# A change to a kernel

A Trainium2 kernel in raw Bass. Each change is traced through the code before it is run; then its result is given, and at the end why.

## The inputs

From the reference program:

~~~python
D_MODEL = 1024
BATCH = 1
SEQ = 128
DEPTH = 2
DEC_BATCH = 1
DEC_SEQ = 256
PAST_LEN = 128
GRID_W = 64
MOD_CHUNKS = 6
EPS = 1e-6
POOL_WIDTH = D_MODEL // 2
POOL_GROUPS = 4
POOL_GROUP_W = POOL_WIDTH // POOL_GROUPS
POOL_WINDOWS = (2, 4, 8, 16)
N_Q_HEADS = 8
N_KV_HEADS = 2
GQA_GROUP = N_Q_HEADS // N_KV_HEADS
HEAD_DIM = 64
ATTN_WIDTH = N_Q_HEADS * HEAD_DIM
KV_WIDTH = N_KV_HEADS * HEAD_DIM
WINDOW = 128
BLOCK = 128
ROPE_BASE = 10000.0
ATTN_SCALE = HEAD_DIM ** -0.5
SSD_HEADS = 16
SSD_HEADDIM = 64
SSD_INNER = SSD_HEADS * SSD_HEADDIM
SSD_GROUPS = 2
HEADS_PER_GROUP = SSD_HEADS // SSD_GROUPS
D_STATE = 128
CONV_W = 5
CHUNK = 128
CONV_CH = SSD_INNER + 2 * SSD_GROUPS * D_STATE
N_BRANCH = 3
D_FF = 4 * D_MODEL
IN_SIZES = (POOL_WIDTH, ATTN_WIDTH, KV_WIDTH, KV_WIDTH, SSD_INNER, CONV_CH, 2 * SSD_HEADS, N_BRANCH * D_MODEL)
IN_COLS = sum(IN_SIZES)
kernel_name = "hybrid_pool_swa_ssd_prefix_dit_step"
~~~

The reference program's inputs, by name, type and shape:

~~~text
x_prompt: float32 [1, 128, 1024]
x_sample: float32 [1, 256, 1024]
cache_k: float32 [1, 2, 128, 2, 64]
cache_v: float32 [1, 2, 128, 2, 64]
state_ssd: float32 [1, 2, 2, 16, 64, 128]
c: float32 [1, 1024]
c_ctx: float32 [1024]
w_mod: float32 [2, 1024, 6144]
b_mod: float32 [2, 6144]
norm1_g: float32 [2, 1024]
norm2_g: float32 [2, 1024]
w_in: float32 [2, 1024, 6944]
pool_w: float32 [2, 4, 128, 128]
pool_scale: float32 [2, 512]
w_pool_o: float32 [2, 512, 1024]
q_norm_g: float32 [2, 64]
k_norm_g: float32 [2, 64]
attn_sink: float32 [2, 8]
w_attn_o: float32 [2, 512, 1024]
conv_w: float32 [2, 5, 1536]
conv_b: float32 [2, 1536]
dt_bias: float32 [2, 2, 16]
a_log: float32 [2, 2, 16]
d_skip: float32 [2, 16]
ssd_norm_g: float32 [2, 1024]
w_ssd_o: float32 [2, 1024, 1024]
w_out: float32 [2, 1024, 1024]
w_mlp1: float32 [2, 1024, 4096]
w_mlp2: float32 [2, 4096, 1024]
~~~

## The kernel

This version passes the check below. Parts that the changes do not touch are left out, as marked.

~~~python
from contextlib import ExitStack
import numpy as np
import concourse.bass as bass
from concourse import mybir
F32 = mybir.dt.float32
F32R = mybir.dt.float32r
ALU = mybir.AluOpType
ACT = mybir.ActivationFunctionType
AX_X = mybir.AxisListType.X
P = 128
D = 1024
KT = D // P
DEPTH = 2
CTX = 128
LAT = 256
T = CTX + LAT
TT = T // P
# ... lines 18 to 27 left out
INNER = 1024
# ... lines 29 to 37 left out
CVW = CTX + 2 + LAT
PPW = 8 + CTX + 8 + LAT + 8
SEG = ((0, CTX), (CTX, T))
STEPS_OF = {"mod1": 1, "mod2": 1, "kvd": 3, "q": 3, "z": 3}
POOL_FILL = (("gpa", 4), ("gpb", 4), ("poa", 2), ("pob", 2))
# ... lines 43 to 60 stand in the diff
        fill = [u for name, n in POOL_FILL + SSD_FILL for u in run(l, name, n)]
        out.append(fill[0])
        for i in range(12):
            out.append(fill[i + 1])
# ... lines 65 to 71 stand in the diff
    return out
ORDER = unit_order()
UNIT = {u: n for n, u in enumerate(ORDER)}
SUMMED = 6
RAW = 8
# ... lines 77 to 79 left out
for _n, (_l, _name, _i) in enumerate(ORDER):
# ... lines 81 to 85 left out
SPLIT_AT = {u: n for n, u in enumerate(SPLIT)}
# ... lines 87 to 112 left out
        elif name in ("poa", "pob", "aoa", "aob"):
# ... lines 114 to 168 left out
def backbone_step(nc, consts, x_prompt, x_sample, cache_k, cache_v, state_ssd, c, c_ctx, w_mod, b_mod, norm1_g,
# ... lines 170 to 192 left out
    with ExitStack() as ctx:
        def sb(name, shape, dt=F32):
            return ctx.enter_context(nc.sbuf_tensor(name, shape, dt))
# ... lines 196 to 198 left out
        def sem(name):
            return ctx.enter_context(nc.semaphore(name))
# ... lines 201 to 203 left out
        xT = sb("xT", [P, KT, T])
# ... lines 205 to 207 left out
        (ahi_all, ahi), (alo_all, alo) = rows_of("ahi"), rows_of("alo")
# ... lines 209 to 215 left out
        xbuf = sb("xbuf", [P, TT, INNER])
# ... lines 217 to 221 left out
        tb = sb("tb", [P, 4, 392])
# ... lines 223 to 228 left out
        modcs = sb("modc", [P, DEPTH, 48, 2])
        coefs = sb("coef", [P, DEPTH, 2, KT, 2])
# ... lines 231 to 234 left out
        bank = [ctx.enter_context(nc.psum_tensor(f"bank{i}", [P, 512], F32)) for i in range(4)]
        seg_ps = ctx.enter_context(nc.psum_tensor("seg_ps", [P, 2, 512], F32))
        y_ps = ctx.enter_context(nc.psum_tensor("y_ps", [P, 2, 512], F32))
        aux = y_ps[:, 1, :]
        ybank = y_ps[:, 0, :]
# ... lines 240 to 242 left out
        ident, upper, lower, ones = const("ident"), const("upper"), const("lower"), const("ones")
# ... lines 244 to 270 left out
        mtmp = tb[:, 2, 0:T]
# ... lines 272 to 276 left out
        adt_slots = tb[:].rearrange("p a b -> p (a b)")[:, 0:6 * P]
        acs_part = tb[:].rearrange("p a b -> p (a b)")[:, 784:784 + 6 * P]
        spread = blo_low[:].rearrange("p k t -> p (k t)")[:, 0:8 * P].rearrange("p (b h i) -> p b h i", b=2, h=4)
        ytmp = tb[:].rearrange("p a b -> p (a b)")[:, 0:512]
# ... lines 281 to 295 left out
        const_loaded, x_loaded, param_loaded, column_loaded = (sem("const_loaded"), sem("x_loaded"), sem("param_loaded"),
                                                               sem("column_loaded"))
        tri_ready, ctrans, csil_ready, c4_ready = (sem("tri_ready"), sem("ctrans"), sem("csil_ready"),
                                                              sem("c4_ready"))
        xtrans, pads_zeroed = sem("xtrans"), sem("pads_zeroed")
# ... lines 301 to 307 stand in the diff
        qkT_done, qkT_ready = sem("qkT_done"), sem("qkT_ready")
        scores_ready, nbias_ready, probs_exp, sexp_ready, probs_ready = (sem("scores_ready"), sem("nbias_ready"),
                                                            sem("probs_exp"), sem("sexp_ready"), sem("probs_ready"))
        sadd_ready = sem("sadd_ready")
        pT_done, pT_ready, pv_done, attn_hi, attn_ready = (sem("pT_done"), sem("pT_ready"), sem("pv_done"),
# ... lines 313 to 338 left out
        kv_out, out_staged, out_stored, ytm_done = sem("kv_out"), sem("out_staged"), sem("out_stored"), sem("ytm_done")
# ... lines 340 to 371 left out
        def tm_cols(i):
            return slice(i * P, (i + 1) * P)
        CV = ((0, P), (CTX + 2, CTX + 2 + P), (CTX + 2 + P, CVW))
        @block.sync
        def _(sp):
            sp.dma_start(cst[:], consts).then_inc(const_loaded, 16)
            sp.dma_start(crow[0:8, :], c_ctx.rearrange("(r p) -> r p", p=P)).then_inc(const_loaded, 16)
            sp.dma_start(crow[8:16, :], c.rearrange("b (r p) -> (b r) p", p=P)).then_inc(const_loaded, 16)
            sp.dma_start(xbuf[:, 0, :], x_prompt.rearrange("b s d -> (b s) d")).then_inc(x_loaded, 16)
            sp.dma_start(xbuf[:, 1:3, :], x_sample.rearrange("b (t s) d -> s (b t) d", s=P)).then_inc(x_loaded, 16)
            def issue(l, name, i, src, width):
                u = UNIT[l, name, i]
                nk = src.shape[0] // P
                if u >= RAW:
                    sp.wait_ge(gemm_step, STEP_ENDS[u - RAW])
# ... lines 387 to 392 left out
            def mod(l, name, i):
                wide(l, name, i, w_mod_r, l * D + (i % 4) * 256, (i // 4 + (4 if name == "mod2" else 0)) * 512)
            def columns_in(l):
                if l:
                    sp.wait_ge(pcol_ready, l)
                for dst, src in ((rows_a[0:60, :], convw_r[l * 60:l * 60 + 60, :]),
# ... lines 399 to 404 left out
                    sp.dma_start(dst, src).then_inc(column_loaded, 16)
            def params_in(l):
                if l:
                    sp.wait_ge(ssd_ready, l * KT)
                for dst, src in ((pw[:], pool_w_r[l * 512:l * 512 + 512, :].rearrange("(g p) d -> p g d", p=P)),
                                 (kvc[:, 0, :], cache_k_r[l * P:l * P + P, :]),
                                 (kvc[:, 1, :], cache_v_r[l * P:l * P + P, :]),
                                 (qg, q_norm_g[l:l + 1, :].to_broadcast([P, 64])),
                                 (kg, k_norm_g[l:l + 1, :].to_broadcast([P, 64])),
                                 (sink, attn_sink[l:l + 1, :].to_broadcast([P, 8])),
                                 (dtb, dtb_r[l:l + 1, :].to_broadcast([P, 32])),
                                 (alog, alog_r[l:l + 1, :].to_broadcast([P, 32])),
                                 (dskip, d_skip[l:l + 1, :].to_broadcast([P, 16]))):
                    sp.dma_start(dst, src).then_inc(param_loaded, 16)
            columns_in(0)
            for i in range(16):
# ... lines 421 to 427 stand in the diff
                        mod(0, "mod2", n)
                for kq in range(4):
                    u = UNIT[l, "kvd", kq]
                    sp.wait_ge(gemm_step, STEP_ENDS[u - RAW])
                    dst = raw[u % RAW].rearrange("p (k n) -> p k n", k=2)
                    src = w_in_r[l * D + kq * 256:l * D + kq * 256 + 256, :].rearrange("(k p) n -> p k n", p=P)
                    sp.dma_start(dst[:, :, 0:256], src[:, :, C_K:C_K + 256]).then_inc(raw_loaded[u % RAW], 16)
                    sp.dma_start(dst[:, :, 256:KVD_COLS], src[:, :, C_DT:C_DT + 32]).then_inc(raw_loaded[u % RAW], 16)
# ... lines 436 to 445 left out
                def load_states(g):
                    for e in range(2):
                        a = (l * 2 + e) * 1024 + g * 512
                        sp.dma_start(stage[:, 1 + e, :].rearrange("p (k n) -> p k n", k=4),
                                     state_r[a:a + 512, :].rearrange("(k p) n -> p k n", p=P)).then_inc(state_loaded, 16)
                def store_states(g):
                    for e in range(2):
                        sp.wait_ge(state_staged, (l * 2 + g) * 2 + e + 1)
                        a = (l * 2 + e) * 1024 + g * 512
                        sp.dma_start(new_state_r[a:a + 512, :].rearrange("(k p) n -> p k n", p=P),
# ... lines 456 to 458 left out
                for r, (load, name, i) in enumerate(rounds):
                    load(name, i)
                    first_mod2("round", r - 1)
                    if r == 0:
                        sp.wait_ge(qkn_ready, l + 1)
                        sp.dma_start(new_k_r[l * P:l * P + P, :], qk[:, 0, 512:640]).then_inc(kv_out, 16)
                        sp.dma_start(new_v_r[l * P:l * P + P, :], val[:, 0, :]).then_inc(kv_out, 16)
                for name, n in SSD_FILL:
                    for i in range(name == "gaa", n):
                        (gate_unit if name in GATES else out_unit)(name, i)
                    if name == "gaa":
                        sp.wait_ge(pmix_done, l * 4 + 4)
                        sp.wait_ge(conv_ready, l * 12 + 12)
                        load_states(0)
                    if name == "aob":
                        store_states(0)
                        sp.wait_ge(state_out, (l * 2 + 1) * 32)
# ... lines 476 to 483 left out
                    for b in range(4):
                        for kh in range(2):
                            tall(l, name, 2 * b + kh, w, l * D + kh * 512, b * 256)
                later = []
# ... lines 488 to 494 stand in the diff
                    q, b, kh = j // 16, (j % 8) // 2, j % 2
                    if j % 16 < 8:
                        tall(l, "mlp", j, w_m1_r, l * D + kh * 512, q * 1024 + b * 256)
                    else:
                        tall(l, "mlp", j, w_m2_r, l * DFF + q * 1024 + kh * 512, b * 256)
                    for n in NEXT_MOD.get(j, ()) if later else ():
# ... lines 501 to 510 stand in the diff
            nc.tensor.transpose(aux[:, 0:16], crow, ident[0:16, 0:16]).then_inc(ctrans, 1)
            pe.wait_ge(x_loaded, 32)
            for k in range(KT):
                if k >= 4:
                    pe.wait_ge(x_mlp, k - 3)
                for t in range(TT):
                    last = nc.tensor.transpose(bank[k % 4][:, tm_cols(t)], xbuf[:, t, tm_cols(k)], ident)
                last.then_inc(xtrans, 1)
            pe.wait_ge(x_mlp, KT)
# ... lines 520 to 522 left out
            for l in range(DEPTH):
                def claim(tile):
# ... lines 525 to 528 left out
                    return bank[b]
# ... lines 530 to 532 left out
                def gemm_cm(name, i, hi, lo, k0, first, last, cols=T):
                    uh, ul = (w.rearrange("p (k n) -> p k n", k=4) for w in halves(UNIT[l, name, i]))
                    for m in range(2):
                        tile = (l, name, 2 * i + m if first and last else i - i % 2 + m)
                        dst = (claim(tile) if first else bank[BANKS[tile][0]])[:, 0:cols]
                        for k in range(4):
                            nc.tensor.matmul(dst, uh[:, k, tm_cols(m)], hi[k0 + k], start=first and k == 0, stop=False)
                            nc.tensor.matmul(dst, uh[:, k, tm_cols(m)], lo[k0 + k], start=False, stop=False)
# ... lines 541 to 554 left out
                def gemm_mod(of, name, i):
# ... lines 556 to 563 left out
                    for k in range(2):
                        a = 60 * (2 * kq + k) + 28 - 4 * n
                        at = 32 * ((2 * kq + k) % 4)
                        ins = nc.tensor.matmul(dst[at:at + 32, :], c4[:, a:a + 32], w[:, k, :], start=i < 2,
                                               stop=i >= (14 if name == "mod1" else 30), skip_group_check=True)
                    ins.then_inc(gemm_step, 1)
                def mod_columns(of, part):
                    n, at = ((4, 384), (8, 416))[part]
                    pe.wait_ge(modrow_ready, of * 2 + part + 1)
                    for j in range(4):
                        ins = nc.tensor.matmul(aux[:, at + 2 * n * j:at + 2 * n * (j + 1)], modrow[:, tm_cols(j)],
                                               comb[:, 0:2 * n], start=True, stop=True, skip_group_check=True)
                    ins.then_inc(modcol_done, 1)
                def row_transposes(of):
                    pe.wait_ge(column_loaded, (of + 1) * 7 * 16)
                    nc.tensor.transpose(aux[:, 0:100], rows_a[:], ident[0:100, 0:100])
                    nc.tensor.transpose(aux[:, 100:148], rows_b[:], ident[0:48, 0:48]).then_inc(ptrans, 1)
                def stats(of, norm, k_range):
                    summed = of or norm
                    for k in k_range:
                        if summed and k == SUMMED - 1:
                            pe.wait_ge(sq_summed, (of * 2 + norm) * (SUMMED - 1))
                        else:
                            pe.wait_ge(sq_ready, (of * 2 + norm) * KT + k + 1)
                        nc.tensor.matmul(ybank[:, 0:T], ones, sq_sum if summed and k < SUMMED else tb[:, k % 2, 0:T],
                                         start=k == (SUMMED - 1 if summed else 0), stop=k == KT - 1).then_inc(sq_used, 1)
                if l == 0:
                    row_transposes(0)
                    for i in range(4):
                        gemm_mod(0, "mod1", i)
                    for k in range(KT):
                        stats(0, 0, (k,))
                        gemm_mod(0, "mod1", 4 + k)
                    for i in range(12, 16):
# ... lines 598 to 604 stand in the diff
                        gemm_mod(0, "mod2", n)
                for kq in range(4):
                    pe.wait_ge(h_ready, l * 2 * KT + 2 * kq + 2)
                    gemm_tm("kvd", kq, KVD_COLS)
                for kq in range(4):
# ... lines 610 to 612 left out
                def x_transposes(j):
# ... lines 614 to 616 left out
                    src = tb[:, 2 + j % 2, 0:CVW] if j < 8 else bc_cm[:, j - 8, :]
                    for t, (a, b) in enumerate(CV):
                        ins = nc.tensor.transpose(seg_ps[:, j % 2, tm_cols(t)], src[:, a:b], ident)
                    ins.then_inc(xtm_done, 1)
                def qk_transposes(tiles):
                    for n in tiles:
# ... lines 623 to 630 left out
                        for i in range(4):
                            src = qk[:, n, tm_cols(i)] if n < TT else kdup[:, i, tm_cols(n - TT)]
                            ins = nc.tensor.transpose(qkT_at[n][:, tm_cols(i)], src, ident)
# ... lines 634 to 643 left out
                def scores(i):
# ... lines 645 to 648 left out
                    for h in range(2):
                        part = slice(64 * h, 64 * h + 64)
# ... lines 651 to 731 left out
                def seg(g, i):
# ... lines 733 to 735 left out
                    for half in range(2):
                        part = slice(64 * g + 32 * half, 64 * g + 32 * half + 32)
# ... lines 738 to 750 left out
                for g in range(2):
# ... lines 752 to 761 left out
                    def yoff(n, t, e, s):
                        single(g, n)
                        a, b = CV[t]
                        nc.tensor.matmul(aux, bc_cm[:, 2 + g, a:b], st[:, s, :], start=True, stop=True).then_inc(aux_done, 1)
# ... lines 766 to 816 left out
                for i in range(4):
                    gemm_cm("gsb", i, ahi, alo, 4 * (i % 2), i % 2 == 0, i % 2 == 1)
                pe.wait_ge(yn_ready, l * TT + TT)
                pe.wait_ge(seg_taken, (l + 1) * 12)
                pe.wait_ge(aux_free, (l + 1) * 26)
                spare = (seg_ps[:, 0, :], seg_ps[:, 1, :], ybank, aux)
                for k in range(KT):
                    if k >= 4:
                        pe.wait_ge(ssd_ready, l * KT + k - 3)
                    for t in range(TT):
                        ins = nc.tensor.transpose(spare[k % 4][:, tm_cols(t)], xbuf[:, t, tm_cols(k)], ident)
                    ins.then_inc(ytrans, 1)
                for b in range(4):
                    for kh in range(2):
                        if b == 0:
                            pe.wait_ge(ssd_ready, l * KT + 4 * kh + 4)
                        gemm_cm("so", 2 * b + kh, ahi, alo, 4 * kh, kh == 0, kh == 1)
                for b in range(4):
                    for kh in range(2):
                        if b == 0:
                            pe.wait_ge(m_ready, l * KT + 4 * kh + 4)
                        gemm_cm("wo", 2 * b + kh, bhi, blo, 4 * kh, kh == 0, kh == 1)
# ... lines 839 to 847 stand in the diff
                        kh = j % 2
                        if j < 8:
                            if j < 2 and q == 0:
                                pe.wait_ge(h_ready, l * 2 * KT + KT + 4 * kh + 4)
# ... lines 852 to 858 left out
                        for n in NEXT_MOD.get(16 * q + j, ()) if later else ():
                            gemm_mod(l + 1, *later[n])
                        if l + 1 < DEPTH and (q, j) == (0, 3):
                            row_transposes(l + 1)
                        if l + 1 < DEPTH and (q, j) == (1, 9):
# ... lines 864 to 878 stand in the diff
            for n, name in enumerate(("ident", "mask1", "mask2")):
                nc.scalar.copy(mask_r[:, n, :], const(name)).then_inc(tri_ready, 1)
            act.wait_ge(ctrans, 1)
            nc.scalar.activation(csil[:].rearrange("p v k -> p (v k)"), aux[:, 0:16], ACT.Silu).then_inc(csil_ready, 1)
            act.wait_ge(csil_ready, 1)
            act.wait_ge(c4_ready, 1)
            nc.scalar.copy(c4[:].rearrange("p (k f) -> p k f", f=60)[:, :, 28:30], csil[:].rearrange("p v k -> p k v"))\
                .then_inc(c4_ready, 1)
            split = [0]
            def weights_to(end):
                while split[0] < end:
# ... lines 890 to 897 left out
                    nc.scalar.copy(dst, src).then_inc(hi_ready, 1)
                    split[0] += 1
            for l in range(DEPTH):
# ... lines 901 to 903 left out
                def done(name, i, m=None, of=l):
                    act.wait_ge(gemm_step, step_end(of, name, i, m))
                def squares(of, norm, k):
                    if norm == 0:
                        act.wait_ge(x_mlp, of * 4 * KT + k + 1)
                    else:
                        act.wait_ge(x_wo, of * KT + k + 1)
                    if k >= 2 and of == norm == 0:
                        act.wait_ge(sq_used, k - 1)
                    elif k >= 2:
                        act.wait_ge(sq_summed, (of * 2 + norm - 1) * (SUMMED - 1) + max(k - 2, 1))
# ... lines 915 to 925 stand in the diff
                    ins.then_inc(h_hi, 1)
                def mod_rows(of, part):
                    name = ("mod1", "mod2")[part]
                    done(name, (15, 31)[part], of=of)
                    if of == 0 and part == 1:
                        act.wait_ge(pooled_ready, 4)
                    if of * 2 + part:
                        act.wait_ge(modcol_done, of * 2 + part)
                    src = seg_ps[:, part, :] if of else bank[BANKS[of, name, 0][0]][:]
                    nc.scalar.copy(modrow, src).then_inc(modrow_ready, 1)
                def column_copy(of):
                    act.wait_ge(ptrans, of + 1)
                    nc.scalar.copy(pcols[:, of, :], aux[:, 0:148]).then_inc(pcol_ready, 1)
                def root(norm, dst):
                    act.wait_ge(sq_used, KT + (l * 2 + norm) * (KT + 1 - SUMMED))
                    nc.scalar.activation(dst, ybank[:, 0:T], ACT.Sqrt, bias=eps, scale=1.0 / D).then_inc(root_ready, 1)
# ... lines 942 to 947 left out
                root(0, tb[:, 0, 0:T])
# ... lines 949 to 954 left out
                for t in range(TT):
# ... lines 956 to 958 left out
                    nc.scalar.copy(val[:, t, :], src[:, 128:256]).then_inc(qkv_ready, 1)
                    nc.scalar.copy(dtr[:, t * 32:t * 32 + 32], src[:, 256:KVD_COLS]).then_inc(kvd_ready, 1)
                act.wait_ge(dt_step, l * 3 + 2)
                nc.scalar.activation(dte, dta, ACT.Exp, scale=-1.0).then_inc(dt_act, 1)
# ... lines 963 to 968 left out
                for t in range(TT):
                    done("q", 3, t)
                    nc.scalar.activation(rtmp[:, t, 512:640], qk[:, t, 512:640], ACT.Square).then_inc(qksq_ready, 1)
                    nc.scalar.activation(rtmp[:, t, 0:512], bank[BANKS[l, "q", t][0]][:], ACT.Square).then_inc(qksq_ready, 1)
                    nc.scalar.copy(qk[:, t, 0:512], bank[BANKS[l, "q", t][0]][:]).then_inc(qkv_ready, 1)
                def conv_in(b):
                    ahead("xbc", 2 * b + 1)
                    for m in range(2):
# ... lines 977 to 982 left out
                        nc.scalar.copy(cpad[:, j % 2, 4 + CTX:4 + T], src[:, CTX:T]).then_inc(cpad_ready, 1)
                def first_tap(b):
                    for j in (2 * b, 2 * b + 1):
# ... lines 986 to 990 left out
                        nc.scalar.activation(tb[:, 2 + j % 2, 0:CVW], cpad[:, j % 2, 0:CVW], ACT.Identity, bias=convb[:, j:j + 1],
                                             scale=convw[:, 0, j:j + 1]).then_inc(tap_ready, 1)
                def conv_out(b):
                    for j in (2 * b, 2 * b + 1):
                        act.wait_ge(conv_ready, l * 12 + j + 1)
                        dst = tb[:, 2 + j % 2, 0:CVW] if j < 8 else bc_cm[:, j - 8, :]
                        nc.scalar.activation(dst, tb[:, 2 + j % 2, 0:CVW], ACT.Silu).then_inc(silu_ready, 1)
                def x_copies(b):
                    for j in (2 * b, 2 * b + 1):
# ... lines 1000 to 1002 left out
                        nc.scalar.copy(dst, src).then_inc(xtm_ready, 1)
                def pool_in(b):
                    ahead("pool", 2 * b + 1)
                    for m in range(2):
# ... lines 1007 to 1010 left out
                        nc.scalar.copy(pu[:, g, 16 + CTX:16 + T], src[:, CTX:T]).then_inc(pu_ready, 1)
# ... lines 1012 to 1018 left out
                def qk_copies(tiles):
                    for n in tiles:
# ... lines 1021 to 1025 left out
                        nc.scalar.copy(dst, src).then_inc(qkT_ready, 1)
# ... lines 1027 to 1029 left out
                nc.scalar.activation(rsq, ssq, ACT.Sqrt, bias=eps, scale=1.0 / HD).then_inc(qkroot_ready, 1)
# ... lines 1031 to 1053 left out
                def attn_round(i):
                    t, hp = i // 4, i % 4
                    act.wait_ge(pv_done, l * 12 + i + 1)
                    nc.scalar.copy(bhi[4 + hp][:, tm_cols(t)], ybank[:, 384:512]).then_inc(attn_hi, 1)
                def pool_round(g):
                    act.wait_ge(pmix_done, l * 4 + g + 1)
                    src = bank[BANKS[l, "pmix", g][0]]
                    nc.scalar.activation(bhi[g][:, :], src[:, 0:T], ACT.Copy, scale=pscol[:, g:g + 1]).then_inc(pmix_hi, 1)
# ... lines 1062 to 1090 left out
                for i in range(12):
# ... lines 1092 to 1094 left out
                    nc.scalar.copy(probT[:, :, 0:n * P], y_ps[:, :, 0:n * P]).then_inc(pT_ready, 1)
# ... lines 1096 to 1107 left out
                nc.scalar.copy(acs_hi, acsT).then_inc(acsT_ready, 1)
                nc.scalar.activation(acs_part, acsT, ACT.Copy, scale=full_part).then_inc(acsT_ready, 1)
                act.wait_ge(cum_done, l + 1)
                nc.scalar.copy(acs, aux[:, 0:96]).then_inc(acs_ready, 1)
                nc.scalar.activation(eac, aux[:, 0:96], ACT.Exp).then_inc(acs_ready, 1)
                nc.scalar.activation(etot, aux[:, 96:192], ACT.Exp).then_inc(acs_ready, 1)
                act.wait_ge(rem_ready, l + 1)
                nc.scalar.activation(wdec, dtm, ACT.Exp).then_inc(decay_ready, 1)
                def seg_exp(g, i):
# ... lines 1117 to 1121 left out
                    nc.scalar.activation(rows, seg_ps[:].rearrange("p b n -> p (b n)"), ACT.Relu, scale=-1.0).then_inc(seg_taken, 1)
                    act.wait_ge(seg_taken, n)
                    nc.scalar.activation(rows, rows, ACT.Exp, scale=-1.0).then_inc(exp_ready, 1)
                def evac(g, n, dst, signal):
                    act.wait_ge(aux_done, (l * 2 + g) * 13 + n + 1)
                    nc.scalar.copy(dst, aux).then_inc(signal, 1)
# ... lines 1128 to 1155 left out
                for n in range(2):
                    ahead("z", 4 * n + 3)
                    for t in range(TT):
# ... lines 1159 to 1164 left out
                        nc.scalar.activation(dtx[:, i % 2, :], bank[BANKS[l, "z", i][0]][:], ACT.Silu).then_inc(zs_ready, 1)
                for t in range(TT):
                    if t == 2:
                        act.wait_ge(ysq_ready, l * TT + 1)
                    act.wait_ge(yz_ready, l * 6 + 4 + t)
                    nc.scalar.activation(ew[:, t % 2].rearrange("p h i -> p (h i)"), xbuf[:, t, :], ACT.Square,
                                         accum_out=ysum[:, t:t + 1]).then_inc(ysq_ready, 1)
                ahead("gsb", 1)
                act.wait_ge(ysq_ready, (l + 1) * TT)
                nc.scalar.activation(yrs, ysum, ACT.Sqrt, bias=eps, scale=1.0 / INNER).then_inc(yroot_ready, 1)
# ... lines 1175 to 1177 left out
                for k in range(KT):
                    act.wait_ge(ytrans, l * KT + k + 1)
                    spare = (seg_ps[:, 0, :], seg_ps[:, 1, :], ybank, aux)[k % 4]
                    nc.scalar.activation(ahi[k][:, :], spare[:, 0:T], ACT.Copy, scale=ssdcol[:, k:k + 1]).then_inc(ssd_hi, 1)
                for b in range(4):
                    ahead("so", 2 * b + 1)
                    for m in range(2):
                        act.wait_ge(merged_full, l * KT + 2 * b + m + 1)
                        nc.scalar.activation(bhi[2 * b + m][:, :], merged[:, 2 * b + m, :], ACT.Copy, scale=0.5).then_inc(m_hi, 1)
                act.wait_ge(modc_ready, l * 2 + 2)
                nc.scalar.copy(ahi_all[:, :, T:T + 2], modcs[:, l, 24:32, :]).then_inc(shift_hi, 1)
                for b in range(4):
                    ahead("wo", 2 * b + 1)
                    for m in range(2):
                        squares(l, 1, 2 * b + m)
# ... lines 1193 to 1198 stand in the diff
                            mod_rows(l + 1, 0)
                        ahead("mlp", 16 * q + 2 * b + 1)
                        for m in range(2):
                            k = 2 * b + m
                            n = (l * 4 + q) * KT + k
# ... lines 1204 to 1206 left out
                            row = tb[:, 2 + k % 2, 0:T]
                            for v, (c, d) in enumerate(SEG):
                                ins = nc.scalar.activation(row[:, c:d], tb[:, k % 2, c:d], ACT.Relu, bias=hbias[:, k % 2, v:v + 1])
                            ins.then_inc(relu_ready, 1)
                            act.wait_ge(relu_ready, n + 1)
                            nc.scalar.activation(bhi[k][:, :], row, ACT.Square).then_inc(hid_hi, 1)
                        if l + 1 < DEPTH and q == 0 and b == 2:
                            column_copy(l + 1)
                    for b in range(4):
                        ahead("mlp", 16 * q + 8 + 2 * b + 1)
# ... lines 1217 to 1226 stand in the diff
            for k in range(KT):
                dve.wait_ge(xtrans, k + 1)
                nc.vector.tensor_copy(xT[:, k, :], bank[k % 4][:, 0:T]).then_inc(x_mlp, 1)
            split, linked = [0], [0]
            def link(ins):
                linked[0] += 1
                ins.then_inc(dve_link, 1)
                dve.wait_ge(dve_link, linked[0])
            def weights_to(end):
                while split[0] < end:
# ... lines 1237 to 1242 left out
                    nc.vector.tensor_tensor(rest, full, top.bitcast(F32), ALU.subtract).then_inc(lo_ready, 1)
                    split[0] += 1
            for l in range(DEPTH):
                convw, convb, n1col, n2col, pscol, ssdcol, bmcol = columns(l)
                modc, coef = modcs[:, l], coefs[:, l]
                def ahead(name, i):
                    weights_to(split_end(l, name, i))
                def done(name, i, m=None):
                    dve.wait_ge(gemm_step, step_end(l, name, i, m))
                def norm_rows():
                    rstd = tb[:, 0, 0:T]
# ... lines 1254 to 1274 stand in the diff
                    dve.wait_ge(h_hi, (l * 2 + 1) * KT + k + 1)
                    for v, (a, b) in enumerate(SEG):
                        ins = nc.vector.scalar_tensor_tensor(alo[k][:, a:b], xT[:, k, a:b], coef[:, 1, k, v:v + 1],
                                                             ahi[k][:, a:b].bitcast(F32), ALU.mult, ALU.subtract)
                    ins.then_inc(h_ready, 1)
                def modulation(of, part):
                    n1, n2, bm = columns(of)[2], columns(of)[3], columns(of)[6]
                    a, b = ((0, 16), (16, 48))[part]
                    n, at = ((4, 384), (8, 416))[part]
                    dve.wait_ge(modcol_done, of * 2 + part + 1)
                    if part == 0:
                        dve.wait_ge(pcol_ready, of + 1)
                    nc.vector.tensor_tensor(modcs[:, of, a:b, :].rearrange("p (n j) v -> p n j v", j=4),
                                            aux[:, at:at + 8 * n].rearrange("p (j n v) -> p n j v", j=4, v=2),
                                            bm[:, a:b].rearrange("p (n j) -> p n j", j=4).unsqueeze(3)
                                            .to_broadcast([P, n, 4, 2]), ALU.add)\
                        .then_inc(modc_ready, 1)
# ... lines 1292 to 1301 stand in the diff
                    dve.wait_ge(state_out, l * 64)
                for a, b in ((0, 2), (2 + CTX, 4 + CTX), (4 + T, 6 + T)):
                    nc.vector.memset(cpad[:, :, a:b], 0.0).then_inc(pads_zeroed, 1)
                for a, b in ((0, 8), (8 + CTX, 16 + CTX), (16 + T, 24 + T)):
                    nc.vector.memset(pu[:, :, a:b], 0.0).then_inc(pads_zeroed, 1)
                dve.wait_ge(param_loaded, (l + 1) * 9 * 16)
                link(nc.vector.tensor_scalar(nsink, sink, -1.0, None, ALU.mult))
                ahead("kvd", 3)
                def conv(channels):
                    for j in channels:
                        dve.wait_ge(tap_ready, l * 12 + j + 1)
                        row, src = tb[:, 2 + j % 2, 0:CVW], cpad[:, j % 2, :]
                        for w in range(1, CONV_W):
                            ins = nc.vector.scalar_tensor_tensor(row, src[:, w:w + CVW], convw[:, w, j:j + 1], row, ALU.mult, ALU.add)
                            if w < CONV_W - 1:
                                link(ins)
                        ins.then_inc(conv_ready, 1)
                def qk_norm():
                    dve.wait_ge(qksq_ready, (l + 1) * 6)
                    heads = [P, TT, NQK, HD]
                    nc.vector.tensor_reduce(ssq, rtmp.rearrange("p t (h d) -> p t h d", d=HD), AX_X, ALU.add).then_inc(qkss_ready, 1)
                    ahead("xbc", 1)
                    dve.wait_ge(qkroot_ready, l + 1)
                    link(nc.vector.reciprocal(rsq, rsq))
                    qkh = qk.rearrange("p t (h d) -> p t h d", d=HD)
                    for t in range(TT):
                        link(nc.vector.tensor_tensor(qkh[:, t], qkh[:, t], rsq[:, 10 * t:10 * t + 10].unsqueeze(2)
                                                     .to_broadcast([P, NQK, HD]), ALU.mult))
                    for t in range(TT):
# ... lines 1331 to 1352 left out
                def softplus():
                    dve.wait_ge(kvd_ready, (l + 1) * TT)
                    by_t = lambda v: v.rearrange("p (t h) -> p t h", t=TT)
                    wide = lambda v: v.unsqueeze(1).to_broadcast([P, TT, 2 * SH])
                    nc.vector.tensor_tensor(by_t(dtv), by_t(dtr), wide(dtb), ALU.add).then_inc(dt_step, 1)
                    dve.wait_ge(dt_step, l * 3 + 1)
                    nc.vector.scalar_tensor_tensor(dta, dtv, -1.0, dtv, ALU.mult, ALU.max).then_inc(dt_step, 1)
                    dve.wait_ge(dt_act, l * 3 + 1)
                    nc.vector.tensor_scalar(dtw, dte, 1.0, None, ALU.add).then_inc(dt_step, 1)
# ... lines 1362 to 1371 left out
                def slot_columns():
                    nc.vector.tensor_copy(adt_slots.rearrange("p (i s h) -> p i s h", s=8, h=4), adt.rearrange("p (i h) -> p i h", h=4)
                                          .unsqueeze(2).to_broadcast([P, 24, 8, 4])).then_inc(adt_ready, 1)
# ... lines 1375 to 1388 left out
                def head_max(i):
# ... lines 1390 to 1396 left out
                    nc.vector.tensor_tensor(sadd, nbias, sink[:, 2 * hp:2 * hp + 2], ALU.add).then_inc(sadd_ready, 1)
# ... lines 1398 to 1405 left out
                def attn_rest(i):
                    t, hp = i // 4, i % 4
                    dve.wait_ge(attn_hi, l * 12 + i + 1)
                    nc.vector.tensor_tensor(blo[4 + hp][:, tm_cols(t)], ybank[:, 384:512], bhi[4 + hp][:, tm_cols(t)].bitcast(F32),
                                            ALU.subtract).then_inc(attn_ready, 1)
                def pooled(g):
                    dve.wait_ge(pwin_ready, l * 4 + g + 1)
                    a, b = 8, 16 + T
                    nc.vector.scalar_tensor_tensor(pu[:, g, a:b], pwin[:, g % 2, a:b], 1.0 / WINDOWS[g], pu[:, g, a:b],
                                                   ALU.mult, ALU.subtract).then_inc(pooled_ready, 1)
                def pool_rest(g):
                    dve.wait_ge(pmix_hi, l * 4 + g + 1)
                    nc.vector.scalar_tensor_tensor(blo[g][:, :], bank[BANKS[l, "pmix", g][0]][:, 0:T], pscol[:, g:g + 1],
                                                   bhi[g][:, :].bitcast(F32), ALU.mult, ALU.subtract).then_inc(pmix_ready, 1)
# ... lines 1420 to 1469 left out
                nc.vector.tensor_scalar(acs_hi, acs_row.bitcast(F32), keep_col, unit_col, ALU.mult, ALU.add).then_inc(rows_ready, 1)
                dve.wait_ge(rows_ready, l * 2 + 1)
                nc.vector.tensor_scalar(acs_row, acs_row.bitcast(F32), keep_row, unit_row, ALU.mult, ALU.add).then_inc(rows_ready, 1)
                dve.wait_ge(acs_ready, l * 3 + 3)
                nc.vector.tensor_tensor(dtm, aux[:, 96:192], acs, ALU.subtract).then_inc(rem_ready, 1)
                dve.wait_ge(decay_ready, l + 1)
                nc.vector.tensor_tensor(wdec, wdec, dta, ALU.mult).then_inc(wdec_ready, 1)
# ... lines 1477 to 1486 left out
                def next_state(g, n, t, e, src, dst):
# ... lines 1488 to 1490 left out
                    nc.vector.tensor_tensor(st[:, dst, :], st[:, dst, :], aux, ALU.add).then_inc(aux_free, 1)
                def y_diag(g, t):
                    cols = slice(g * 512, g * 512 + 512)
                    dve.wait_ge(xd_ready, (l * 2 + g) * 3 + t + 1)
                    dve.wait_ge(ydiag_done, (l * 2 + g) * 6 + 2 * t + 2)
                    nc.vector.tensor_tensor(xbuf[:, t, cols], xbuf[:, t, cols], ybank, ALU.add).then_inc(y_free, 1)
                    dve.wait_ge(y_free, (l * 2 + g) * 3 + t + 1)
                def y_off(g, n, t, e):
                    cols = slice(g * 512, g * 512 + 512)
                    dve.wait_ge(aux_done, (l * 2 + g) * 13 + n + 1)
                    nc.vector.tensor_tensor(heads(ytmp), heads(aux), per_head(eac, t, e, g), ALU.mult).then_inc(aux_free, 1)
# ... lines 1502 to 1541 left out
                for n in range(2):
                    ahead("z", 4 * n + 3)
                    for t in range(TT):
                        cols = slice(n * 512, n * 512 + 512)
# ... lines 1546 to 1551 left out
                for t in range(TT):
                    nc.vector.tensor_scalar(xbuf[:, t, :], xbuf[:, t, :], yrs[:, t:t + 1], None, ALU.mult).then_inc(yn_ready, 1)
                ahead("gsb", 3)
                for k in range(KT):
                    dve.wait_ge(ssd_hi, l * KT + k + 1)
                    spare = (seg_ps[:, 0, :], seg_ps[:, 1, :], ybank, aux)[k % 4]
                    nc.vector.scalar_tensor_tensor(alo[k][:, :], spare[:, 0:T], ssdcol[:, k:k + 1], ahi[k][:, :].bitcast(F32),
                                                   ALU.mult, ALU.subtract).then_inc(ssd_ready, 1)
                for b in range(4):
                    ahead("so", 2 * b + 1)
                    for m in range(2):
# ... lines 1563 to 1566 left out
                        nc.vector.tensor_tensor(merged[:, k, :], merged[:, k, :], mtmp, ALU.add).then_inc(merged_full, 1)
                        dve.wait_ge(m_hi, l * KT + k + 1)
                        nc.vector.scalar_tensor_tensor(blo[k][:, :], merged[:, k, :], 0.5, bhi[k][:, :].bitcast(F32), ALU.mult,
                                                       ALU.subtract).then_inc(m_ready, 1)
# ... lines 1571 to 1591 left out
                for q in range(4):
                    for b in range(4):
                        ahead("mlp", 16 * q + 2 * b + 1)
                        n = (l * 4 + q) * KT + 2 * b
                        for m in range(2):
# ... lines 1597 to 1601 left out
                            nc.vector.tensor_tensor(tb[:, m, 0:T], psum[:, 0:T], rstd2, ALU.mult).then_inc(scaled_ready, 1)
                        for m in range(2):
                            k = 2 * b + m
                            row = tb[:, 2 + m, 0:T]
                            dve.wait_ge(relu_ready, n + m + 1)
                            nc.vector.tensor_tensor(tb[:, m, 0:T], row, row, ALU.mult).then_inc(hid_sq, 1)
# ... lines 1608 to 1620 left out
        def _(pool):
            pool_links = [0]
            def link(ins):
                pool_links[0] += 1
                ins.then_inc(pool_link, 1)
                pool.wait_ge(pool_link, pool_links[0])
            def square_sum(of, norm):
                for n in range(1, SUMMED):
                    pool.wait_ge(sq_ready, (of * 2 + norm) * KT + n + 1)
                    if n > 1:
                        pool.wait_ge(sq_summed, (of * 2 + norm - 1) * (SUMMED - 1) + n - 1)
                    nc.gpsimd.tensor_tensor(sq_sum, tb[:, 0, 0:T] if n == 1 else sq_sum, tb[:, n % 2, 0:T], ALU.add)\
                        .then_inc(sq_summed, 1)
            for l in range(DEPTH):
# ... lines 1635 to 1651 left out
                def spread_rows(g, i):
                    if i >= 2 or g:
                        pool.wait_ge(seg_done, (l * 2 + g) * 6 + i - 1)
                    nc.gpsimd.tensor_tensor(spread[:, i % 2], acs_col[:, i, :].bitcast(F32).unsqueeze(1).to_broadcast([P, 4, P]),
                                            own_head.unsqueeze(2).to_broadcast([P, 4, P]), ALU.mult).then_inc(spread_ready, 1)
# ... lines 1657 to 1720 left out
~~~

## The check

Each version is built for the chip and then run in the instruction-level simulator with its race detector on. The run must end, and the outputs must be finite and agree with the reference within bounds. A version can fail by a data race, a semaphore race, a deadlock, NaN or inf, wrong values, a read of memory that it has not written, or a refusal by the build. The simulator fills memory that was never written with NaN and refuses most reads of bytes that still belong to an earlier tile.

## Change 1, to the kernel above

~~~diff
--- before.py
+++ after.py
@@ -43,18 +43,19 @@
 SSD_FILL = (("gaa", 4), ("aoa", 2), ("gab", 4), ("aob", 2), ("gsa", 4))
 SSD_SLOTS = ((1, 1, 1, 0, 1, 0, 1, 0, 0, 1, 0, 1, 0), (1, 1, 1, 1, 1, 0, 1, 0, 0, 1, 0, 1, 0))
 MOD_GAP = 4
+MOD_START = 8
 IN_ORDER = [("xbc", 0), ("xbc", 1), ("pool", 0), ("pool", 1), ("xbc", 2), ("xbc", 3), ("pool", 2), ("pool", 3)]
 IN_ORDER += [("xbc", i) for i in range(4, 12)]
 MIX_ROUND = 2
 FIRST_MOD2 = {("pool", 1): range(0, 4), ("pool", 3): range(4, 8), ("xbc", 7): range(8, 12), ("xbc", 11): range(12, 16),
               **{("round", i): range(16 + 2 * i, 18 + 2 * i) for i in range(8)}}
-NEXT_MOD = {6 * n + 5: range(MOD_GAP + 4 * n, MOD_GAP + 4 * n + 4) for n in range(10)}
+NEXT_MOD = {6 * n + 5: range(MOD_GAP + 4 * n, MOD_GAP + 4 * n + 4) for n in range(9)}
 def unit_order():
     def run(l, name, n, first=0):
         return [(l, name, i) for i in range(first, first + n)]
     out = []
     for l in range(DEPTH):
-        out += run(0, "mod1", 16) if l == 0 else run(l, "mod2", MOD_GAP, 32 - MOD_GAP)
+        out += run(0, "mod1", 16) if l == 0 else run(l, "mod2", MOD_START, 32 - MOD_START)
         out += run(l, "kvd", 4) + run(l, "q", 4)
         for name, i in IN_ORDER:
             out += [(l, name, i)] + [(0, "mod2", n) for n in FIRST_MOD2.get((name, i), ()) if l == 0]
@@ -65,7 +66,7 @@
             out += [(0, "mod2", n) for n in FIRST_MOD2.get(("round", i), ()) if l == 0]
         out += fill[13:]
         out += run(l, "z", 8) + run(l, "gsb", 4) + run(l, "so", 8) + run(l, "wo", 8)
-        mods = run(l + 1, "mod1", 16) + run(l + 1, "mod2", 32 - MOD_GAP) if l + 1 < DEPTH else []
+        mods = run(l + 1, "mod1", 16) + run(l + 1, "mod2", 32 - MOD_START) if l + 1 < DEPTH else []
         out += mods[0:MOD_GAP]
         for i in range(64):
             out += run(l, "mlp", 1, i) + [mods[n] for n in NEXT_MOD.get(i, ()) if mods]
@@ -301,7 +302,7 @@
         ptrans, pcol_ready = sem("ptrans"), sem("pcol_ready")
         sq_ready, sq_used, sq_summed = sem("sq_ready"), sem("sq_used"), sem("sq_summed")
         modrow_ready, modcol_done, modc_ready = sem("modrow_ready"), sem("modcol_done"), sem("modc_ready")
-        t_ready, h_hi, h_ready = sem("t_ready"), sem("h_hi"), sem("h_ready")
+        t_ready, h_row, h_hi, h_ready, coef_ready = sem("t_ready"), sem("h_row"), sem("h_hi"), sem("h_ready"), sem("coef_ready")
         x_wo, x_mlp = sem("x_wo"), sem("x_mlp")
         qkv_ready, qksq_ready, qkn_ready, qkrot_ready = (sem("qkv_ready"), sem("qksq_ready"), sem("qkn_ready"),
                                                          sem("qkrot_ready"))
@@ -421,7 +422,7 @@
                 mod(0, "mod1", i)
             params_in(0)
             for l in range(DEPTH):
-                for i in range(32 - MOD_GAP, 32 if l else 0):
+                for i in range(32 - MOD_START, 32 if l else 0):
                     mod(l, "mod2", i)
                 def first_mod2(name, i):
                     for n in FIRST_MOD2.get((name, i), ()) if l == 0 else ():
@@ -488,7 +489,7 @@
                 if l + 1 < DEPTH:
                     columns_in(l + 1)
                     params_in(l + 1)
-                    later = [("mod1", i) for i in range(16)] + [("mod2", i) for i in range(32 - MOD_GAP)]
+                    later = [("mod1", i) for i in range(16)] + [("mod2", i) for i in range(32 - MOD_START)]
                     for name, i in later[0:MOD_GAP]:
                         mod(l + 1, name, i)
                 for j in range(64):
@@ -501,10 +502,13 @@
                         mod(l + 1, *later[n])
             sp.wait_ge(state_out, DEPTH * 64)
             sp.wait_ge(kv_out, DEPTH * 32)
-            sp.wait_ge(out_staged, KT)
-            sp.dma_start(y_prompt.rearrange("b s d -> (b s) d"), xbuf[:, 0, :]).then_inc(out_stored, 16)
-            sp.dma_start(y_sample.rearrange("b (t s) d -> s (b t) d", s=P), xbuf[:, 1:3, :]).then_inc(out_stored, 16)
-            sp.wait_ge(out_stored, 32)
+            for b in range(4):
+                cols = slice(b * 256, b * 256 + 256)
+                sp.wait_ge(out_staged, 2 * b + 2)
+                sp.dma_start(y_prompt.rearrange("b s d -> (b s) d")[:, cols], xbuf[:, 0, cols]).then_inc(out_stored, 16)
+                sp.dma_start(y_sample.rearrange("b (t s) d -> s (b t) d", s=P)[:, :, cols], xbuf[:, 1:3, cols])\
+                    .then_inc(out_stored, 16)
+            sp.wait_ge(out_stored, 128)
         @block.tensor
         def _(pe):
             pe.wait_ge(const_loaded, 48)
@@ -598,7 +602,7 @@
                         gemm_mod(0, "mod1", i)
                     mod_columns(0, 0)
                 else:
-                    for i in range(32 - MOD_GAP, 32):
+                    for i in range(32 - MOD_START, 32):
                         gemm_mod(l, "mod2", i)
                 def first_mod2(name, i):
                     for n in FIRST_MOD2.get((name, i), ()) if l == 0 else ():
@@ -839,9 +843,17 @@
                 stats(l, 1, (SUMMED - 1,))
                 later = []
                 if l + 1 < DEPTH:
-                    later = [("mod1", i) for i in range(16)] + [("mod2", i) for i in range(32 - MOD_GAP)]
+                    later = [("mod1", i) for i in range(16)] + [("mod2", i) for i in range(32 - MOD_START)]
                     for name, i in later[0:MOD_GAP]:
                         gemm_mod(l + 1, name, i)
+                def out_transposes(k_range):
+                    for k in k_range:
+                        pe.wait_ge(x_mlp, DEPTH * 4 * KT + k + 1)
+                        if k >= 4:
+                            pe.wait_ge(out_staged, k - 3)
+                        for t in range(TT):
+                            ins = nc.tensor.transpose(spare[k % 4][:, tm_cols(t)], xT[:, k, tm_cols(t)], ident)
+                        ins.then_inc(ytm_done, 1)
                 hx, lx = ([t[:, k, :] for k in range(KT)] for t in (ahi_all, alo_all))
                 for q in range(4):
                     for j in range(16):
@@ -864,15 +876,12 @@
                             mod_columns(l + 1, 0)
                         if l + 1 < DEPTH and (q, j) == (3, 15):
                             stats(l + 1, 0, (SUMMED - 1,))
+                        if l + 1 == DEPTH and q == 3 and j in (11, 13, 15):
+                            out_transposes((j - 11, j - 10))
                 if l + 1 < DEPTH:
                     stats(l + 1, 0, (6, 7))
-            pe.wait_ge(x_mlp, (DEPTH * 4 + 1) * KT)
-            for k in range(KT):
-                if k >= 4:
-                    pe.wait_ge(out_staged, k - 3)
-                for t in range(TT):
-                    ins = nc.tensor.transpose(bank[k % 4][:, tm_cols(t)], xT[:, k, tm_cols(t)], ident)
-                ins.then_inc(ytm_done, 1)
+                else:
+                    out_transposes((6, 7))
         @block.scalar
         def _(act):
             act.wait_ge(const_loaded, 48)
@@ -915,11 +924,16 @@
                     nc.scalar.activation(tb[:, k % 2, 0:T], xT[:, k, :], ACT.Square).then_inc(sq_ready, 1)
                 def h_rows(k_range):
                     for k in k_range:
+                        if k == 0:
+                            act.wait_ge(coef_ready, l * 2 + 1)
                         act.wait_ge(t_ready, l * KT + k + 1)
+                        row = tb[:, 1 + k % 3, 0:T]
                         for v, (a, b) in enumerate(SEG):
-                            ins = nc.scalar.activation(ahi[k][:, a:b], tb[:, 2 + k % 2, a:b], ACT.Identity,
-                                                       bias=modcs[:, l, k, v:v + 1], scale=coefs[:, l, 0, k, v:v + 1])
-                        ins.then_inc(h_hi, 1)
+                            ins = nc.scalar.activation(row[:, a:b], row[:, a:b], ACT.Identity, bias=modcs[:, l, k, v:v + 1],
+                                                       scale=coefs[:, l, 0, k, v:v + 1])
+                        ins.then_inc(h_row, 1)
+                        act.wait_ge(h_row, l * KT + k + 1)
+                        nc.scalar.copy(ahi[k][:, :], row).then_inc(h_hi, 1)
                 def scaled_hi(k):
                     for v, (a, b) in enumerate(SEG):
                         ins = nc.scalar.activation(ahi[k][:, a:b], xT[:, k, a:b], ACT.Copy, scale=coefs[:, l, 1, k, v:v + 1])
@@ -1193,6 +1207,12 @@
                         scaled_hi(2 * b + m)
                 ahead("mlp", 0)
                 root(1, rstd2)
+                def out_rows(k_range):
+                    for k in k_range:
+                        act.wait_ge(ytm_done, k + 1)
+                        src = (seg_ps[:, 0, :], seg_ps[:, 1, :], ybank, aux)[k % 4]
+                        nc.scalar.copy(xbuf[:, :, tm_cols(k)], src[:, 0:T].rearrange("p (t n) -> p t n", t=TT))\
+                            .then_inc(out_staged, 1)
                 for q in range(4):
                     for b in range(4):
                         if l + 1 < DEPTH and (q, b) == (1, 3):
@@ -1217,10 +1237,10 @@
                         if l + 1 < DEPTH and q == 3:
                             squares(l + 1, 0, 2 * b)
                             squares(l + 1, 0, 2 * b + 1)
-            for k in range(KT):
-                act.wait_ge(ytm_done, k + 1)
-                nc.scalar.copy(xbuf[:, :, tm_cols(k)], bank[k % 4][:, 0:T].rearrange("p (t n) -> p t n", t=TT))\
-                    .then_inc(out_staged, 1)
+                        elif q == 3 and b >= 2:
+                            out_rows((2 * b - 4, 2 * b - 3))
+                if l + 1 == DEPTH:
+                    out_rows(range(4, KT))
         @block.vector
         def _(dve):
             nc.vector.memset(c4[:], 0.0).then_inc(c4_ready, 1)
@@ -1254,21 +1274,18 @@
                     dve.wait_ge(root_ready, l * 2 + 1)
                     link(nc.vector.reciprocal(rstd, rstd))
                     def scaled(k):
-                        nc.vector.tensor_tensor(tb[:, 2 + k % 2, 0:T], xT[:, k, :], rstd, ALU.mult).then_inc(t_ready, 1)
-                    scaled(0)
-                    scaled(1)
+                        nc.vector.tensor_tensor(tb[:, 1 + k % 3, 0:T], xT[:, k, :], rstd, ALU.mult).then_inc(t_ready, 1)
+                    for k in range(3):
+                        scaled(k)
+                    if l == 0:
+                        modulation(0, 0)
                     for k in range(KT):
                         dve.wait_ge(h_hi, l * 2 * KT + k + 1)
-                        row = tb[:, 2 + k % 2, :]
-                        for v, (a, b) in enumerate(SEG):
-                            ins = nc.vector.tensor_scalar(row[:, a:b], row[:, a:b], coef[:, 0, k, v:v + 1], modc[:, k, v:v + 1],
-                                                          ALU.mult, ALU.add)
-                        link(ins)
-                        nc.vector.tensor_tensor(alo[k][:, :], row[:, 0:T], ahi[k][:, :].bitcast(F32), ALU.subtract)\
+                        nc.vector.tensor_tensor(alo[k][:, :], tb[:, 1 + k % 3, 0:T], ahi[k][:, :].bitcast(F32), ALU.subtract)\
                             .then_inc(h_ready, 1)
-                        if k + 2 < KT:
+                        if k + 3 < KT:
                             dve.wait_ge(h_ready, l * 2 * KT + k + 1)
-                            scaled(k + 2)
+                            scaled(k + 3)
                         if k % 2:
                             weights_to(SPLIT_AT[UNIT[l, "kvd", k // 2]] + 1)
                 def scaled_lo(k):
@@ -1292,10 +1309,9 @@
                     dve.wait_ge(modc_ready, of * 2 + part + 1)
                     gain = (n1, n2)[part]
                     s = (8, 32)[part]
-                    link(nc.vector.scalar_tensor_tensor(coefs[:, of, part], modcs[:, of, s:s + 8, :], 1.0,
-                                                        gain.unsqueeze(2).to_broadcast([P, KT, 2]), ALU.add, ALU.mult))
-                if l == 0:
-                    modulation(0, 0)
+                    nc.vector.scalar_tensor_tensor(coefs[:, of, part], modcs[:, of, s:s + 8, :], 1.0,
+                                                   gain.unsqueeze(2).to_broadcast([P, KT, 2]), ALU.add, ALU.mult)                        .then_inc(coef_ready, 1)
+                    dve.wait_ge(coef_ready, of * 2 + part + 1)
                 norm_rows()
                 if l:
                     dve.wait_ge(ssd_ready, l * KT)
~~~

### Trace

**Step 1. The hunks in order.**
- `MOD_START = 8`; `NEXT_MOD` has 9 entries. `unit_order` puts eight mod2 units before layer 1's kvd, with `mods` of length 40.
- New semaphores `h_row`, `coef_ready`.
- SP: mod2 ranges from 24; output stores in four column blocks, `out_stored` total 128.
- PE: mod2 ranges; `out_transposes` into `spare` (seg_ps 0/1, ybank, aux) inside the last MLP quarter.
- ACT: `h_rows` works in place in tb slots 1..3, then copies to `ahi`; `out_rows` replaces the tail loop.
- DVE: `scaled` uses slots `1 + k % 3`, three deep; the affine and its link are gone; `modulation(0, 0)` moves inside `norm_rows`; `link` becomes `coef_ready`.

**Step 2. Do the unit lists agree?** `mods` holds 16 + 24 = 40. `mods[0:4]` go first, then n = 0..8 gives 4..39 at j = 5, 11, ..., 53: exactly 40. `later` on SP and PE has the same 40 in the same order. Layer 1 opens with mod2 24..31 on SP, PE and in `ORDER`. For l = 0, SP's `range(24, 0)` is empty. mod1 ends with n = 2 at j = 17, before `mod_columns(l + 1, 0)` at (1, 9), j = 25.

**Step 3. Raw ring at the layer boundary.** `sp.wait_ge(gemm_step, STEP_ENDS[u - RAW])` with RAW = 8. Before, kvd 0 reused the slot of mlp 60; now it reuses that of mod2 24. PE runs mod2 24 after `stats(l + 1, 0, (6, 7))`, which needs squares 6 and 7, which need x_mlp for k = 6, 7. Could `ahead("mlp", 63)` on ACT or DVE ask for a kvd split before those squares or x updates? That would be a cycle. It depends on `split_end`, whose body is left out. The printed lines show kvd splits requested in `norm_rows` by `weights_to(SPLIT_AT[UNIT[l, "kvd", k // 2]] + 1)`, after the root, and there the mod2 units depend on nothing from the norm. kvd 3 needs mod2 27, and q 0..3 need mod2 28..31, all free to run. The look-ahead remains unseen; no printed line makes the cycle.

**Step 4. tb slot 1.** Slot 1 held odd squares. `scaled(0)` writes it after `root_ready`. `root` waits for `sq_used` of all stats, so PE has read square 7. Pool reads slot 1 at n = 5 in layer 1; stats for `SUMMED - 1` waits for five `sq_summed`, so the chain Pool, PE, ACT, DVE covers it. rstd in slot 0 is not touched by 1..3.

**Step 5. The h rows.** k = 0, 1, 2 use slots 1, 2, 3; k = 3 reuses slot 1. ACT waits `t_ready` k+1, writes the row in place, waits `h_row` l*8+k+1 and copies. The wait between the two ACT instructions covers the read-after-write. DVE waits `h_hi` k+1, which follows ACT's read, then subtracts; then it waits `h_ready` l*16+k+1 before `scaled(k + 3)` overwrites the slot. Middle trip k = 4: slot 2, refilled by k = 7. Last: `k + 3 < KT` stops at k = 4. `h_row` counts 8 per layer, `h_hi` and `h_ready` 16. `ahi[k][:, :]` takes 0:T elsewhere from `spare[:, 0:T]`, so shapes match. hi + lo still rebuild the row.

**Step 6. Removed protection after the loop.** The last rows sit in slots 3, 1, 2 (k = 5, 6, 7). ACT's conv taps write slots 2 and 3 after xbc products; PE began them after kvd 3 had waited h_ready for all eight. DVE's `adt_slots` covers slots 0 and 1, behind ACT through `h_hi` and behind DVE's own rows through `h_ready`, which PE waits for before kvd 3, and DVE's later wait for `kvd_ready`.

**Step 7. Moved modulation(0, 0).** DVE now first waits for `root_ready`, then `modcol_done` 1. Does this close a loop? Root needs stats 0..7; on PE those precede `mod_columns(0, 0)`, which needs ACT's `mod_rows`. `gemm_mod` reads c4 and raw weights, not DVE's splits. ACT's `mod_rows(0, 0)` must already precede `h_rows`, because formerly t_ready came after modulation. No cycle. `modulation` is defined before `norm_rows()` is called, though after its def.

ACT reads coefs and modcs after `coef_ready >= l*2+1`. The increments come in order (0,0), (0,1), (1,0), (1,1), each followed by DVE's own wait; values 1 and 3 fit. The coefs write follows a wait on `modc_ready`, so modcs is covered too. DVE's read of aux is over before h_ready lets PE into kvd.

**Step 8. out_transposes.** x_mlp is 8 initially plus 8 per quarter; before (1, 3) it is 64, so `DEPTH * 4 * KT + k + 1` names the final update of k. At j = 11, k = 0, 1 come from products 8, 9; at j = 13, k = 2, 3; at j = 15, k = 4, 5; then 6, 7. Each product pair is earlier in PE order.

Deadlock with ACT? `ahead` for 61 precedes `out_rows((0, 1))`; `ahead` for 63 precedes `out_rows((2, 3))`. PE at j = 15 waits out_staged 1 and 2, which ACT supplies at b = 2, needing only transposes from j = 11. k = 6, 7 need 3 and 4, from b = 3. DVE waits on none of these new signals in the printed lines.

**Step 9. Banks.** MLP products claim `bank[b]`; `spare` is four other banks. Layer 1 has no next-layer mods or stats. ybank's last reader is the rstd2 root, ordered ahead of x_mlp through every MLP row; aux and seg_ps readers of the SSD and modulation are also earlier in that chain. k and k + 4 share a bank, guarded by `out_staged` k - 3. The Trainium skill's PSUM page says engines must be kept apart per bank; each ACT read waits ytm_done k+1 and each rewrite waits its copy. `spare` is bound earlier in the PE loop. The source is SBUF xT, the destination PSUM, and ACT reads PSUM: legal.

**Step 10. Output.** `out_staged >= 2*b+2` covers columns b*256 to b*256+255. Eight DMAs of 16 make 128. xbuf's earlier readers, PE's `ytrans` and DVE's norm, precede so/wo and the MLP. The blocks are disjoint, so staging block b+1 does not meet the store of block b.

**Step 11. Weighing.** The riskiest new access is the tb slot 1 reuse, closed by root's `sq_used` wait and the `h_hi`/`h_ready` pair. The riskiest unseen point is the split look-ahead across eight mod2 units; the printed lines do not make it fail. The forecast is a pass.

Verdict before the run: it passes the check (chance of passing: 75 in 100).

### Result

The version passed the check. It also gave the right result on a Trainium2 chip.

## Why change 1 passed

A near version failed with a data race:

~~~text
RaceCondition: Single-core race (core 0)
WRITE(modc) without proper synchronization with prior op READ(modc) which is Activation instruction #18, but this WRITE is only synchronized with Activation instructions through #16.
Prior Instruction I-9922 : ACT Activation wait:S[t_ready]>=1 out=[dt.float32@tb_set+392:[[1568, 128], [1, 128]]] in=[dt.float32@tb_set+392:[[1568, 128], [1, 128]], dt.float32@modc_set:[[192, 128], [1, 1]], dt.float32@coef_set:[[64, 128], [1, 1]], 0] func=ActivationFunctionType.Identity 
[cut]
~~~

From that version to this one:

~~~diff
--- before.py
+++ after.py
@@ -303,5 +303,5 @@
         sq_ready, sq_used, sq_summed = sem("sq_ready"), sem("sq_used"), sem("sq_summed")
         modrow_ready, modcol_done, modc_ready = sem("modrow_ready"), sem("modcol_done"), sem("modc_ready")
-        t_ready, h_row, h_hi, h_ready = sem("t_ready"), sem("h_row"), sem("h_hi"), sem("h_ready")
+        t_ready, h_row, h_hi, h_ready, coef_ready = sem("t_ready"), sem("h_row"), sem("h_hi"), sem("h_ready"), sem("coef_ready")
         x_wo, x_mlp = sem("x_wo"), sem("x_mlp")
         qkv_ready, qksq_ready, qkn_ready, qkrot_ready = (sem("qkv_ready"), sem("qksq_ready"), sem("qkn_ready"),
@@ -925,4 +925,6 @@
                 def h_rows(k_range):
                     for k in k_range:
+                        if k == 0:
+                            act.wait_ge(coef_ready, l * 2 + 1)
                         act.wait_ge(t_ready, l * KT + k + 1)
                         row = tb[:, 1 + k % 3, 0:T]
@@ -1308,6 +1310,7 @@
                     gain = (n1, n2)[part]
                     s = (8, 32)[part]
-                    link(nc.vector.scalar_tensor_tensor(coefs[:, of, part], modcs[:, of, s:s + 8, :], 1.0,
-                                                        gain.unsqueeze(2).to_broadcast([P, KT, 2]), ALU.add, ALU.mult))
+                    nc.vector.scalar_tensor_tensor(coefs[:, of, part], modcs[:, of, s:s + 8, :], 1.0,
+                                                   gain.unsqueeze(2).to_broadcast([P, KT, 2]), ALU.add, ALU.mult)                        .then_inc(coef_ready, 1)
+                    dve.wait_ge(coef_ready, of * 2 + part + 1)
                 norm_rows()
                 if l:
~~~

The easiest place to break is the moved `modulation(0, 0)`. It now runs in `norm_rows` after `scaled(k)` for k = 0, 1, 2, so `t_ready` reaches 1 before DVE writes `modcs` and `coefs`. ACT's `h_rows` reads both as bias and scale. Before the change, modulation preceded every `t_ready` increment on DVE and ended in a `link`, so `t_ready` alone protected those reads.

The near version had only `link`, which is DVE waiting on its own `dve_link`. Its message shows the ACT Identity (I-9922) with `wait:S[t_ready]>=1`, reading `modc_set` and `coef_set`, and the WRITE(modc) ordered only after Activation #16, not #18. Read and write were unordered.

Here the `coefs` instruction increments `coef_ready`, and ACT does `act.wait_ge(coef_ready, l * 2 + 1)` at k = 0. That instruction is issued after `dve.wait_ge(modc_ready, of * 2 + part + 1)`, so the one wait covers `modcs` as well as `coefs`. The values are 1 for layer 0 and 3 for layer 1, and the increments all come from DVE, in that order. Later k follow on ACT's queue.

The deciding rule comes from the message: a cross-engine read and write need a semaphore between them. The architecture page of the Trainium skill agrees that engines synchronize only through semaphores.

The trace in hindsight. The forecast was right. Step 7 decided it: it took the moved modulation, found ACT's wait on `coef_ready` with values 1 and 3, and noted that `modc_ready` makes it cover `modcs`. It did not spell out that `t_ready` had ceased to give this order; the final step named tb slot 1 as riskiest instead. Step 3's look-ahead rested on the unprinted `split_end`, Step 7's claim about what `gemm_mod` reads on left-out lines, and Step 9's bank claim on the unprinted part of `claim`. The pass settles that the look-ahead does not deadlock and that the simulator finds no race or conflict there.

To carry over. When a producer is moved after the increment that another engine waits on, check every operand that wait used to cover, bias and scale included, and find the new semaphore on the last of those writes.
